# A change to a kernel

A Trainium2 kernel in raw Bass. Each change is traced through the code before it is run; then its result is given, and at the end why.

## The inputs

From the reference program:

~~~python
D_MODEL = 1024
BATCH = 1
SEQ = 512
DEPTH = 1
EPS = 1e-6
D_FF = 2816
FFN_RES_WEIGHT = 0.5
CONV_DIM = D_MODEL
CONV_K = 3
GLA_HEADS = 4
GLA_DK = D_MODEL // 2 // GLA_HEADS
GLA_DV = D_MODEL // GLA_HEADS
GLA_QK = GLA_HEADS * GLA_DK
GLA_V = GLA_HEADS * GLA_DV
GATE_RANK = 16
GATE_TAU = 16.0
CHUNK = 64
IN_SIZES = (CONV_DIM, CONV_DIM, CONV_DIM, GLA_QK, GLA_QK, GLA_V, GATE_RANK, GLA_V, D_MODEL, D_MODEL)
IN_COLS = sum(IN_SIZES)
SPLIT_POINTS = tuple(int(s) for s in np.cumsum(IN_SIZES)[:-1])
GRID_W = 64
NA_HEADS = 8
NA_HEAD_DIM = 64
NA_WIDTH = NA_HEADS * NA_HEAD_DIM
NA_ROWS = 8
NA_COLS = 16
RET_HEADS = 4
RET_QK_DIM = 64
RET_V_DIM = 2 * RET_QK_DIM
RET_QK_WIDTH = RET_HEADS * RET_QK_DIM
RET_V_WIDTH = RET_HEADS * RET_V_DIM
RET_CHUNK = 128
ROPE_BASE = 10000.0
MIX_WIDTH = NA_WIDTH + RET_V_WIDTH
IN_WIDTH = 3 * NA_WIDTH + 2 * RET_QK_WIDTH + 2 * RET_V_WIDTH
D_FF_2 = 4 * D_MODEL
NEG = -1e30
F32 = jnp.float32
_drawn_inputs = setup_inputs
def setup_inputs(seed=0):
    out = dict(first_inputs(seed))
    for name, value in second_inputs(seed + 1).items():
        if name != "x":
            out[name + "_2"] = value
    return out
def setup_inputs(seed=0):
    import zlib
    import numpy as np
    out = dict(_drawn_inputs(seed))
    spreads = {}
    factors = {'norm_ffn1_g': 3.689,
     'gate_b': 3.791,
     'gla_norm_g': 8.0,
     'norm_ffn2_g': 6.05,
     'na_rpb_2': 127.178,
     'ret_norm_gain_2': 18.836,
     'norm_mix_2': 3.119,
     'norm_mlp_2': 9.711,
     'norm_final_2': 19.085}
    for name, (base, spread) in spreads.items():
        noise = np.random.default_rng([zlib.crc32(name.encode()), seed]).standard_normal(out[name].shape)
        drawn = base * np.exp(spread * noise) if base else spread * noise
        out[name] = __import__('jax').numpy.asarray(drawn.astype(out[name].dtype))
    for name, factor in factors.items():
        out[name] = (out[name] * factor).astype(out[name].dtype)
    return out
~~~

## The kernel

This version passes the check below. Parts that the changes do not touch are left out, as marked.

~~~python
from contextlib import ExitStack
import numpy as np
import concourse.bass as bass
from concourse import mybir
ALU = mybir.AluOpType
ACT = mybir.ActivationFunctionType
AX_X = mybir.AxisListType.X
F32 = mybir.dt.float32
F32R = mybir.dt.float32r
I32 = mybir.dt.int32
P = 128
T = 512
D = 1024
KT = D // P
# ... lines 15 to 17 left out
KB = 1024
# ... lines 19 to 41 left out
    def add(self, ins):
        ins.then_inc(self.sem, 1)
        self.n += 1
# ... lines 45 to 51 left out
def _units():
    plan = []
    def add(name, n, k0, k1, banks):
        plan.append((name, n, k0, k1, banks))
# ... lines 56 to 63 left out
    def rows(name, count, banks, *inputs):
        U0[name] = len(plan)
        for i in range(count):
            for w in inputs:
                add(w, i, 0, 8, banks)
# ... lines 69 to 74 left out
    rows("glr", 1, 3, "w_glr")
    wide("v", "w_v", 2)
    rows("qk", 4, 3, "w_q", "w_k")
    rows("conv", 8, 3, "w_cc", "w_cu", "w_cb")
    rows("ga", 8, 3, "w_ga", "w_oc")
    rows("r", 8, 3, "w_r")
    rows("gb", 8, 3, "w_gb")
    rows("og", 8, 3, "w_og")
    rows("o", 8, 3, "w_o")
# ... lines 84 to 86 left out
    rows("rot", 2, 2, "w_rq", "w_rk")
    rows("nqk", 4, 2, "w_nq", "w_nk")
    rows("rg", 4, 2, "w_rg")
    rows("out2", 8, 7, "w_out2")
# ... lines 91 to 96 left out
    before, at, done = {}, 0, 0
# ... lines 98 to 110 left out
    return at - 1, before
_at, _before = _units()
NU = len(UNITS)
END = [(_at + i) % 7 for i in range(6)]
END_PREV = [[u for u in range(NU - 1) if BANK[u] == b][-1] for b in END]
def blocks(u):
    name, n, k0, k1 = UNITS[u]
    return 8 if k1 - k0 == 2 else k1 - k0
SEMS = [
    "raw0", "raw1", "raw2", "fd0", "fd1", "fd2", "fd3", "x0", "x1", "x2", "x3", "x4", "x5", "x6", "x7", "vec", "ident",
    "mixc", "gd", "rope", "nam", "rb0", "rb1", "vb0", "vb1", "vb2", "vb3", "out",
    "wh", "wl", "fh", "fl", "pe", "ev", "vo", "ao", "ones",
    "hh", "hl", "sq", "ss", "ah", "al", "nsum", "nm", "na", "r", "tsum", "r4m", "r4s", "rt", "rrow", "rrow2",
# ... lines 124 to 130 stand in the diff
]
def build(nc, dr, out):
    at = [int(nc.sbuf_base)]
    def sb(name, shape, dt=F32, off=None):
        nb = 4 * int(np.prod(shape[1:]))
        if off is None:
            off = (at[0] + 31) // 32 * 32
            at[0] = off + nb
        t = nc.alloc_sbuf_tensor_at(name, list(shape), dt, offset=off)
        return t, off
    X, _ = sb("X", [P, KT, T])
    Hhi, oHhi = sb("Hhi", [P, KT, T], F32R)
    Hlo, oHlo = sb("Hlo", [P, KT, T], F32R)
    Ahi, oAhi = sb("Ahi", [P, KT, T], F32R)
    Alo, oAlo = sb("Alo", [P, KT, T], F32R)
# ... lines 146 to 148 left out
    R, _ = sb("R", [P, T])
    SS, _ = sb("SS", [P, T])
    SS2, _ = sb("SS2", [P, T])
    TM = [sb(f"tm{i}", [P, T + 2])[0] for i in range(NTMP)]
    vec, _ = sb("vec", [P, NVEC])
    gfm, _ = sb("gfm", [P, 8])
    ident, _ = sb("ident", [P, P])
    ones, _ = sb("ones", [P, P])
    st, _ = sb("st", [P, 8, 16])
    rt, _ = sb("rt", [P, 16])
    rt2, _ = sb("rt2", [P, 16])
    small, _ = sb("small", [P, 108])
    M = (at[0] + 31) // 32 * 32
    VT, _ = sb("VT", [P, 4, D], off=M)
    MC, _ = sb("MC", [P, KT, T], off=M)
    QR, _ = sb("QR", [P, 4, T], off=M + 16 * KB)
    KR, _ = sb("KR", [P, 4, T], off=M + 24 * KB)
    O, _ = sb("O", [P, KT, T], off=M + 16 * KB)
    MGhi, _ = sb("MGhi", [P, KT, T], F32R, off=M + 16 * KB)
    QI, _ = sb("QI", [P, 4, T], off=M + 32 * KB)
    KS, _ = sb("KS", [P, 4, T], off=M + 40 * KB)
    SG, _ = sb("SG", [P, KT, T], off=M + 32 * KB)
    MGlo, _ = sb("MGlo", [P, KT, T], F32R, off=M + 32 * KB)
    KST, _ = sb("KST", [P, T], off=M + 48 * KB)
    ST, _ = sb("ST", [P, T], off=M + 50 * KB)
    STATE, _ = sb("STATE", [P, 4, 256], off=M + 52 * KB)
    QO, _ = sb("QO", [P, 2, 256], off=M + 56 * KB)
    KE, _ = sb("KE", [P, 2, 256], off=M + 58 * KB)
    SCM, _ = sb("SCM", [P, T], off=M + 60 * KB)
    CAU, _ = sb("CAU", [P, T], off=M + 62 * KB)
    EBD, _ = sb("EBD", [P, 4, 4, 8], off=M + 64 * KB)
    NQ, _ = sb("NQ", [P, 4, T], off=M)
    NK, _ = sb("NK", [P, 4, T], off=M + 8 * KB)
    VB, _ = sb("VB", [P, 8, T], off=M + 16 * KB)
    RB = [sb(f"RB{i}", [P, 2, BW], off=M + 32 * KB + 2304 * i)[0] for i in range(2)]
    NAM, _ = sb("NAM", [P, 3, 32], off=M + 37 * KB)
    RQ, _ = sb("RQ", [P, 2, T], off=M + 38 * KB)
    RK, _ = sb("RK", [P, 2, T], off=M + 42 * KB)
    RV, _ = sb("RV", [P, 4, T], off=M + 46 * KB)
    NV, _ = sb("NV", [P, 4, T], off=oAhi + 8 * KB)
    ROPE, _ = sb("ROPE", [P, 2, T], off=oAlo + 8 * KB)
    GD, _ = sb("GD", [P, GW], off=oAlo + 12 * KB)
    DG, _ = sb("DG", [P, 4, P], off=M + 54 * KB)
    KFB, _ = sb("KFB", [P, 2, 4, P], off=M + 56 * KB)
    RS, _ = sb("RS", [P, T], off=M + 62 * KB)
    SFB = [sb(f"SFB{h}", [P, 4, P], off=o)[0]
# ... lines 195 to 200 stand in the diff
    YH, _ = sb("YH", [P, 4, T], off=oAhi + 8 * KB)
    assert M + 64 * KB + 512 <= 229376, M
    PS = nc.alloc_psum_tensor("ps", [P, 8, 512], F32)
# ... lines 204 to 211 stand in the diff
    def f32(ap):
        return ap.bitcast(F32)
    def vc(name, i=0, n=1):
        return vec[:, VECO[name] + i:VECO[name] + i + n]
    def chunks(ap):
        return ap.rearrange("p (c t) -> p c t", t=C64)
    def four(ap):
        return ap.rearrange("p (c t) -> p c t", c=4)
    def osl(i):
        return 4 * (i % 2) + i // 2
    def src(u):
        name, n, k0, k1 = UNITS[u]
        return dr[name][n, :, k0:k1, :]
# ... lines 225 to 239 left out
    def sp_program(sp):
# ... lines 241 to 245 left out
        for u in range(1, NU):
# ... lines 247 to 253 left out
            cb = u - 2 - U0["rot"]
            if 0 <= cb < 4:
                for i in range(8):
                    sp.wait_ge(s["nvt"], i // 2 + 1)
# ... lines 258 to 263 left out
            sp.dma_start(out[i:i + 2, :, tc].rearrange("n p t -> p n t"), X[:, i:i + 2, tc]).then_inc(s["out"], 16)
        sp.wait_ge(s["out"], 16 * len(STORES))
    def pool_program(pool):
        pool.dma_start(vec[:, :], dr["vec"]).then_inc(s["vec"], 16)
        pool.dma_start(ident[:, :], dr["ident"]).then_inc(s["ident"], 16)
        def raw_bias(hp):
            for j in range(2):
                pool.dma_start(RB[hp % 2][:, j, :], dr["rpb"][2 * hp + j]).then_inc(s[f"rb{hp % 2}"], 16)
        pool.wait_ge(s["pe"], LAST2 + 1)
        raw_bias(0)
        raw_bias(1)
        pool.wait_ge(s["rvm"], 1)
        for t in range(4):
# ... lines 277 to 284 stand in the diff
            if p >= 4:
                pool.wait_ge(s["nat"], p - 2)
            for q in range(2):
                cb = (p + q) % 4
                pool.tensor_tensor(
                    s_tile(p, q).rearrange("p (h i j) -> p h i j", h=2, j=32),
                    RB[hp % 2][:, :, 16 + OFF[cb]:16 + OFF[cb] + 256].rearrange("p h (i j) -> p h i j", j=32),
                    NAM[:, PAT[cb], :].unsqueeze(1).unsqueeze(1).broadcast_to([P, 2, 8, 32]),
                    ALU.add).then_inc(s["ng"], 1)
            if p % 4 == 2 and hp < 2:
                pool.wait_ge(s["ng"], p + 2)
                raw_bias(hp + 2)
    def act_program(act):
        own = Own(act, s["ao"])
        def hi(u):
            if u >= NU:
                return
            n = 128 * blocks(u)
            act.wait_ge(s[f"raw{u % 3}"], 16 * (u // 3 + (u % 3 > 0)))
            if u >= 3:
                act.wait_ge(s["pe"], u - 2)
            act.activation(WH[u % 3][:, 0:n], RAW[u % 3][:, 0:n], ACT.Copy).then_inc(s["wh"], 1)
        def to_h(n, g):
            act.activation(Hhi[:, n, :], X[:, n, :], ACT.Copy, scale=g).then_inc(s["hh"], 1)
        def square(n):
            act.activation(SS[:, :] if n == 0 else TA[n % 2], X[:, n, :], ACT.Square).then_inc(s["sq"], 1)
        def rows(c, m, y, t):
            act.wait_ge(s["nm"], c)
            own.add(act.activation(y, m, ACT.Ln))
            own.wait()
            own.add(act.activation(y, y, ACT.Exp, scale=-0.5))
            own.wait()
            act.activation(t, y, ACT.Square).then_inc(s["na"], 1)
        def norm(c):
            act.preload_act_table_set(LN_SET)
            rows(c, TA[6], TA[7], TA[8])
# ... lines 321 to 323 left out
        def ffn(f, after):
# ... lines 325 to 327 left out
            for g, (a, b) in enumerate(FG):
                for j in range(a, b):
                    u = GU[f, g] + 2 * (j - a)
                    hi(u + 2)
# ... lines 332 to 335 left out
                    hi(u + 3)
# ... lines 337 to 340 left out
                    act.activation(Ahi[:, j - a, :], TA[6 + j % 2], ACT.Copy).then_inc(s["ah"], 1)
                for n in range(KT):
                    u = DN[f, g] + n
                    hi(u + 2)
# ... lines 345 to 350 left out
        def after2(n):
# ... lines 352 to 355 left out
            act.activation(SS2[:, :] if n == 0 else TA[2 + n % 2], X[:, n, :], ACT.Square,
# ... lines 357 to 365 left out
        def gla_mid(n):
            if n % 2 == 0:
                if 0 <= (n - 6) // 2 < 4:
                    rows(2 + (n - 6) // 2, TA[7], TA[8], TA[6])
# ... lines 370 to 399 left out
        hi(1)
# ... lines 401 to 408 left out
        hi(U0["glr"] + 2)
        for i in range(8):
# ... lines 411 to 413 left out
            hi(u + 2)
# ... lines 415 to 428 left out
        for n in range(32):
            u = U0["qk"] + n
            hi(u + 2)
            gla_mid(n)
            if n >= 8:
# ... lines 434 to 437 left out
                if j == 2:
                    act.wait_ge(s["cvr"], i + 1)
                    act.activation(Ahi[:, i, :], TA[1], ACT.Copy).then_inc(s["ah"], 1)
            gla_end(n)
        for i in range(8):
            u = U0["ga"] + 2 * i
            hi(u + 2)
            act.wait_ge(s["ev"], EVN[u])
            act.activation(TA[2 + i % 2], TA[i % 2], ACT.Sigmoid).then_inc(s["gas"], 1)
            hi(u + 3)
        for i in range(8):
            u = U0["r"] + i
            hi(u + 2)
# ... lines 451 to 453 left out
            act.activation(Ahi[:, i, :], TA[4 + i % 2], ACT.Copy).then_inc(s["ah"], 1)
        for i in range(8):
            u = U0["gb"] + i
            hi(u + 2)
            act.wait_ge(s["ev"], EVN[u])
            act.activation(SG[:, i, :], TA[i % 2], ACT.Sigmoid).then_inc(s["sgs"], 1)
        for i in range(8):
            hi(U0["og"] + i + 2)
            act.wait_ge(s["mgm"], i + 1)
            act.activation(MGhi[:, i, :], TA[2 + i % 2], ACT.Copy).then_inc(s["mgh"], 1)
        for n in range(KT):
            u = U0["o"] + n
            hi(u + 2)
# ... lines 467 to 474 left out
        for i in range(4):
            u = U0["nv"] + i
            hi(u + 2)
# ... lines 478 to 480 left out
            if i == 3:
                act.wait_ge(s["rt"], 2)
                for t in range(4):
# ... lines 484 to 487 left out
                    act.activation(NV[:, t, :], BK[3 + t][:, :], ACT.Copy, scale=rt[:, t:t + 1]).then_inc(s["nvt"], 1)
        act.preload_act_table_set(LN_SET)
        act.activation(L1, vc("dec", 0, 16), ACT.Exp).then_inc(s["lga"], 1)
        act.wait_ge(s["lgv"], 1)
        act.activation(LG, L2, ACT.Ln).then_inc(s["lga"], 1)
        act.wait_ge(s["lgv"], 2)
        own.add(act.activation(E128, LG[:, 12:16], ACT.Exp, scale=128.0))
        act.wait_ge(s["dgm"], 1)
        act.activation(DG[:, :, :], DG[:, :, :], ACT.Exp).then_inc(s["dg"], 1)
        for i in range(4):
            u = U0["rv"] + i
            hi(u + 2)
            if i == 3:
                for t in range(4):
# ... lines 502 to 505 left out
                    for h in range(4):
                        act.activation(RV[:, t, h * P:h * P + P], BK[3 + t][:, h * P:h * P + P], ACT.Copy,
                                       scale=rt[:, t:t + 1],
                                       accum_out=small[:, 24 + 4 * t + h:25 + 4 * t + h]).then_inc(s["rvt"], 1)
        def ret_x(hp):
            if hp > 0:
                act.wait_ge(s["rq"], 2 * hp)
            act.activation(XF[:, :], GD[:, P:2 * P], ACT.Exp, scale=LG[:, 8 + hp:9 + hp]).then_inc(s["rxf"], 1)
            act.activation(XB[:, :], GD[:, 2 * P:3 * P], ACT.Exp, scale=LG[:, 10 + hp:11 + hp]).then_inc(s["rxf"], 1)
        def ret_k(hp):
            ps = four(BK[7][:, :])
            act.wait_ge(s["rkt"], hp + 1)
            for j in range(2):
                for d, col in enumerate((127, 0)):
                    act.activation(KFB[:, j, :, 64 * d:64 * d + 64], ps[:, :, 64 * j:64 * j + 64], ACT.Copy,
# ... lines 521 to 527 stand in the diff
            if h == 0:
                for cb in range(4):
                    act.wait_ge(s[f"vb{cb}"], 128)
            act.wait_ge(s["ro"], h + 1)
            act.activation(YH[:, h, :], BK[RB_O[h]][:, :], ACT.Copy).then_inc(s["roa"], 1)
            act.activation(RT[RT_Q[h]], BK[RB_O[h]][:, :], ACT.Square).then_inc(s["roa"], 1)
        def na_e(p):
            for q in range(2):
                s3 = s_tile(p, q).rearrange("p (h k) -> p h k", h=2)
                nm, rs, ri = smalls(q)
                act.wait_ge(s["nmx"], p + q + 1)
                for j in range(2):
                    act.activation(s3[:, j, :], s3[:, j, :], ACT.Exp, bias=nm[:, j:j + 1],
                                   accum_out=rs[:, j:j + 1]).then_inc(s["nex"], 1)
        def na_t(p):
            act.wait_ge(s["nat"], p + 1)
            act.activation(PT[p % 3], BK[5][:, :], ACT.Copy).then_inc(s["ntc"], 1)
        def na_o(hp):
            act.wait_ge(s["nop"], hp + 1)
            act.activation(Ahi[:, hp, :].rearrange("p (r c q) -> p r c q", r=8, q=16),
                           BK[6][:, :].rearrange("p (c r q) -> p r c q", c=4, q=16), ACT.Copy).then_inc(s["nah"], 1)
        def rg_silu(i):
            act.wait_ge(s["ev"], EVN[U0["rg"] + i])
            act.activation(RT[RT_G[i]], RT[RT_G[i]], ACT.Silu).then_inc(s["rgs"], 1)
        def rg_out(i):
            act.wait_ge(s["rgo"], i + 1)
# ... lines 554 to 560 stand in the diff
                for q in range(4):
                    act.activation(o[32 * q:32 * q + 32, :], t[32 * (q ^ 1):32 * (q ^ 1) + 32, :],
                                   ACT.Copy).then_inc(s["rsw"], 1)
            if n in (1, 4):
                ret_x(n // 4)
            if n in (3, 5):
                ret_k(n // 5)
            if n == 4:
                ret_kv(0)
                ret_kv(1)
# ... lines 571 to 599 stand in the diff
        for g in range(4):
            for j in range(8):
                hi(MLP_UP[g] + j + 2)
                if g == 0 and j == 0:
                    norm(11)
                act.wait_ge(s["upv"], 8 * g + j + 1)
                act.activation(Ahi[:, j, :], TA[2 + j % 2], ACT.Copy).then_inc(s["ah"], 1)
            for n in range(KT - (g == 3)):
                u = MLP_DN[g] + n
                if g == 3 and n == 5:
                    act.preload_act_table_set(LN_SET)
                hi(u + 2)
                if g == 3:
                    act.wait_ge(s["ev"], EVN[u])
# ... lines 614 to 630 left out
    def dve_program(dve):
        own = Own(dve, s["vo"])
        def lo(u):
            if u >= NU:
                return
            n = 128 * blocks(u)
            dve.wait_ge(s["wh"], u)
            dve.tensor_tensor(WL[u % 3][:, 0:n], RAW[u % 3][:, 0:n], f32(WH[u % 3][:, 0:n]),
                              ALU.subtract).then_inc(s["wl"], 1)
        def to_h(base, n, g):
            dve.wait_ge(s["hh"], base + n + 1)
            dve.scalar_tensor_tensor(out=Hlo[:, n, :], in0=X[:, n, :], scalar=g, in1=f32(Hhi[:, n, :]),
                                     op0=ALU.mult, op1=ALU.subtract).then_inc(s["hl"], 1)
        def add_square(n, sq, ss):
            dve.wait_ge(s["sq"], sq + n + 1)
            if n > 0:
                dve.wait_ge(s["ss"], ss + n - 1)
                dve.tensor_tensor(SS[:, :], SS[:, :], TA[n % 2], ALU.add).then_inc(s["ss"], 1)
        def mean(c, m, n):
            dve.wait_ge(s["nsum"], c)
            dve.tensor_scalar(m, BK[7][:, :], 1.0 / n, EPS, ALU.mult, ALU.add).then_inc(s["nm"], 1)
# ... lines 652 to 681 left out
        def a_lo(base, j, src):
            dve.wait_ge(s["ah"], base + j + 1)
            dve.tensor_tensor(Alo[:, j, :], src, f32(Ahi[:, j, :]), ALU.subtract).then_inc(s["al"], 1)
        def ffn(f, after):
# ... lines 686 to 689 left out
            for g, (a, b) in enumerate(FG):
                for j in range(a, b):
                    u = GU[f, g] + 2 * (j - a)
                    lo(u + 2)
# ... lines 694 to 697 left out
                    lo(u + 3)
# ... lines 699 to 707 left out
                for n in range(KT):
                    u = DN[f, g] + n
                    lo(u + 2)
# ... lines 711 to 719 left out
        def after2(n):
            to_h(24, n, gfm[:, n:n + 1])
            dve.wait_ge(s["sq"], 24 + 2 * n + 2)
            if n > 0:
                dve.wait_ge(s["ss"], 21 + 2 * n - 2)
                dve.tensor_tensor(SS[:, :], SS[:, :], TA[n % 2], ALU.add).then_inc(s["ss"], 1)
                dve.tensor_tensor(SS2[:, :], SS2[:, :], TA[2 + n % 2], ALU.add).then_inc(s["ss"], 1)
        def gate(h):
# ... lines 728 to 731 left out
            own.add(dve.scalar_tensor_tensor(out=m, in0=z, scalar=0.0, in1=e1, op0=ALU.min, op1=ALU.subtract))
            own.wait()
            own.add(dve.tensor_tensor_scan(KS[:, h, :], SCM[:, :], m, 0.0, ALU.mult, ALU.add))
        def decays(h):
            b3 = chunks(KS[:, h, :])
            own.wait()
            dve.tensor_tensor(chunks(TA[0]), b3, b3[:, :, 31:32].broadcast_to([P, 8, C64]),
                              ALU.subtract).then_inc(s["dd"], 1)
            dve.tensor_tensor(chunks(TA[3]), b3[:, :, 63:64].broadcast_to([P, 8, C64]), b3,
                              ALU.subtract).then_inc(s["dd"], 1)
# ... lines 742 to 841 left out
        for n in range(KT):
            if n < 4:
                c = slice(256 * n, 256 * n + 256)
                dve.wait_ge(s["fh"], n + 1)
                dve.tensor_tensor(WL[0][:, c], RAW[0][:, c], f32(WH[0][:, c]), ALU.subtract).then_inc(s["fl"], 1)
            to_h(0, n, vc("g1", n))
        lo(1)
# ... lines 849 to 852 left out
        lo(U0["glr"] + 2)
        for i in range(8):
            lo(U0["v"] + i + 2)
# ... lines 856 to 867 left out
        for n in range(32):
            u = U0["qk"] + n
            lo(u + 2)
# ... lines 871 to 878 left out
        for i in range(8):
            u = U0["ga"] + 2 * i
            lo(u + 2)
            times_r(u, TA[i % 2])
            lo(u + 3)
# ... lines 884 to 886 left out
        for i in range(8):
            u = U0["r"] + i
            lo(u + 2)
# ... lines 890 to 896 left out
        for i in range(8):
            u = U0["gb"] + i
            lo(u + 2)
# ... lines 900 to 903 left out
        for i in range(8):
            u = U0["og"] + i
            lo(u + 2)
# ... lines 907 to 911 left out
            dve.tensor_tensor(MGlo[:, i, :], TA[2 + i % 2], f32(MGhi[:, i, :]), ALU.subtract).then_inc(s["mgl"], 1)
        for n in range(KT):
            u = U0["o"] + n
            lo(u + 2)
# ... lines 916 to 920 left out
        for i in range(4):
            lo(U0["nv"] + i + 2)
# ... lines 923 to 934 left out
            if i == 2:
                spread(4)
                dve.wait_ge(s["rrow2"], 1)
                own.add(dve.tensor_copy(SS2[:, :], BK[2][:, :]))
                own.wait()
        dve.wait_ge(s["lga"], 1)
        dve.tensor_scalar(L2, L1, -1.0, 1.0, ALU.mult, ALU.add).then_inc(s["lgv"], 1)
        dve.wait_ge(s["lgv"], 1)
# ... lines 943 to 949 left out
        dve.wait_ge(s["lga"], 2)
        own.wait()
        dve.tensor_tensor(LG, LG, L3, ALU.mult).then_inc(s["lgv"], 1)
        dve.wait_ge(s["lgv"], 2)
# ... lines 954 to 959 left out
        for h in range(4):
            grow = dve.scalar_tensor_tensor(out=DG[:, h, :], in0=GD[:, 0:P], scalar=L1[:, 4 + h:5 + h],
                                            in1=DG[:, h, :], op0=ALU.mult, op1=ALU.min)
            if h == 3:
                grow.then_inc(s["dgm"], 1)
        for i in range(4):
            lo(U0["rv"] + i + 2)
            for n in (2 * i, 2 * i + 1):
                own.add(dve.scalar_tensor_tensor(out=X[:, n, :], in0=X[:, n, :], scalar=vc("gf", n), in1=SS2[:, :],
                                                 op0=ALU.mult, op1=ALU.mult))
        dve.wait_ge(s["rvt"], 16)
        dve.tensor_scalar(small[:, 24:40], small[:, 24:40], 1.0 / P, None, ALU.mult).then_inc(s["rvm"], 1)
        def turn(n):
            t, o = TA[n % 2], TA[2 + n % 2]
            if n == 0:
                dve.wait_ge(s["rope"], 16)
            dve.wait_ge(s["rsw"], 4 * n + 4)
            own.add(dve.tensor_tensor(t, t, ROPE[:, 0, :], ALU.mult))
            own.add(dve.tensor_tensor(o, o, ROPE[:, 1, :], ALU.mult))
            own.wait()
# ... lines 980 to 988 stand in the diff
                                                 op0=ALU.mult, op1=ALU.add))
                back = dve.scalar_tensor_tensor(out=SFB[h][64:P, 1 - step, :], in0=SFB[h][64:P, 2 - step, :],
                                                scalar=E128[64:P, h:h + 1], in1=kv[64:P, 2 - step, :],
                                                op0=ALU.mult, op1=ALU.add)
                if step == 0:
                    own.add(back)
                    own.wait()
                else:
                    back.then_inc(s["rst"], 1)
        def ret_q(h):
            hs = slice(64 * (h % 2), 64 * (h % 2) + 64)
            dve.wait_ge(s["rot"], 1 + h // 2 * 2)
            dve.wait_ge(s["rxf"], h // 2 * 2 + 2)
            own.add(dve.tensor_tensor(four(QFB[h][0:64, :]), four(RQ[hs, h // 2, :]),
                                      XF[hs, :].unsqueeze(1).broadcast_to([64, 4, P]), ALU.mult))
            dve.tensor_tensor(four(QFB[h][64:P, :]), four(RQ[hs, h // 2, :]),
# ... lines 1005 to 1011 stand in the diff
            own.wait()
            dve.tensor_scalar(TA[6], BK[RB_O[h]][:, :], 1.0 / P, EPS, ALU.mult, ALU.add).then_inc(s["nm"], 1)
        def ret_y(h):
            own.add(newton(7 + h, TA[6], TA[7], TA[8])(TA[6]))
            own.wait()
            own.add(dve.tensor_tensor(YH[:, h, :], YH[:, h, :], TA[6], ALU.mult))
        def na_s(p):
            for q in range(2):
                s3 = s_tile(p, q).rearrange("p (h k) -> p h k", h=2)
                nm, rs, ri = smalls(q)
                dve.wait_ge(s["nsc"], p // 2 + 1)
                dve.wait_ge(s["ng"], p + q + 1)
                dve.tensor_tensor(s3, PS[:, 3:5, 256 * q:256 * q + 256], s3, ALU.add).then_inc(s["nsd"], 1)
                dve.wait_ge(s["nsd"], p + q + 1)
                dve.tensor_reduce(nm, s3, AX_X, ALU.max, negate=True).then_inc(s["nmx"], 1)
        def na_x(p):
            for q in range(2):
                s3 = s_tile(p, q).rearrange("p (h k) -> p h k", h=2)
                nm, rs, ri = smalls(q)
                dve.wait_ge(s["nex"], 2 * (p + q) + 2)
                own.add(dve.reciprocal(ri, rs))
                own.wait()
                own.add(dve.tensor_scalar(s3[:, 0, :], s3[:, 0, :], ri[:, 0:1], None, ALU.mult))
                dve.tensor_scalar(s3[:, 1, :], s3[:, 1, :], ri[:, 1:2], None, ALU.mult).then_inc(s["nxd"], 1)
        def na_o(hp):
            dve.wait_ge(s["nah"], hp + 1)
            dve.tensor_tensor(Alo[:, hp, :].rearrange("p (r c q) -> p r c q", r=8, q=16),
                              BK[6][:, :].rearrange("p (c r q) -> p r c q", c=4, q=16),
                              f32(Ahi[:, hp, :].rearrange("p (r c q) -> p r c q", r=8, q=16)),
                              ALU.subtract).then_inc(s["nal"], 1)
        def rg_out(i):
            g = RT[RT_G[i]]
            dve.wait_ge(s["rgs"], i + 1)
# ... lines 1045 to 1059 stand in the diff
                ret_kv(0)
                ret_kv(1)
                ret_s(0)
# ... lines 1063 to 1080 stand in the diff
                if n > 1:
                    dve.wait_ge(s["rot"], n - 1)
                dve.wait_ge(s["pe"], u + 1)
                dve.scalar_tensor_tensor(out=TA[n % 2], in0=BK[BANK[u]][:, :], scalar=0.125 if n % 2 else 1.0,
                                         in1=R[:, :], op0=ALU.mult, op1=ALU.mult).then_inc(s["ev"], 1)
            elif n < 12 and n % 2 == 0:
                dve.wait_ge(s["pe"], u + 1)
                dve.tensor_tensor(NQ[:, (n - 4) // 2, :].rearrange("p (c r q) -> p r c q", c=4, q=16),
                                  BK[BANK[u]][:, :].rearrange("p (r c q) -> p r c q", r=8, q=16),
                                  R[:, :].rearrange("p (r c q) -> p r c q", r=8, q=16), ALU.mult).then_inc(s["ev"], 1)
            elif n < 12:
                dve.wait_ge(s["pe"], u + 1)
                dve.scalar_tensor_tensor(out=NK[:, (n - 4) // 2, :], in0=BK[BANK[u]][:, :], scalar=0.125,
                                         in1=R[:, :], op0=ALU.mult, op1=ALU.mult).then_inc(s["ev"], 1)
            else:
# ... lines 1096 to 1111 stand in the diff
        for g in range(4):
            for j in range(8):
                u = MLP_UP[g] + j
                lo(u + 2)
                if g == 0 and j == 0:
                    norm(11, 5)
                times_r(u, TA[j % 2])
                dve.wait_ge(s["ev"], EVN[u])
                dve.scalar_tensor_tensor(out=TA[2 + j % 2], in0=TA[j % 2], scalar=0.0, in1=TA[j % 2], op0=ALU.max,
                                         op1=ALU.mult).then_inc(s["upv"], 1)
                dve.wait_ge(s["upv"], 8 * g + j + 1)
                a_lo(60 + 8 * g, j, TA[2 + j % 2])
            for n in range(KT - (g == 3)):
                u = MLP_DN[g] + n
                lo(u + 2)
# ... lines 1127 to 1165 left out
    def pe_program(pe):
        def unit(u, hi, lo, ready="", base=0, mid=None):
# ... lines 1168 to 1173 left out
            for k in range(nb):
# ... lines 1175 to 1181 left out
                pe.matmul(ps, wh[:, c], hi[:, k, :], start=(k == 0), stop=False)
                pe.matmul(ps, wh[:, c], lo[:, k, :], start=False, stop=False)
                last = pe.matmul(ps, wl[:, c], hi[:, k, :], start=False, stop=(k == nb - 1))
# ... lines 1185 to 1208 left out
        def ffn(f, ready):
            for g, (a, b) in enumerate(FG):
                for j in range(a, b):
                    u = GU[f, g] + 2 * (j - a)
                    if j == 0:
                        unit(u, Hhi, Hlo, "hl", 16 * f)
                        if f == 1:
                            pe.wait_ge(s["ss"], 21)
                            rows_sum(SS[:, :])
# ... lines 1218 to 1220 left out
                    if f == 0 and j == 0:
                        pe.wait_ge(s["ones"], 1)
                        pe.wait_ge(s["ss"], 7)
                        rows_sum(SS[:, :])
                for n in range(KT):
                    if n == 0:
                        unit(DN[f, g], Ahi, Alo, "al", 38 * f + a)
                    else:
                        unit(DN[f, g] + n, Ahi, Alo)
# ... lines 1230 to 1248 left out
        def rv_free(t):
            pe.wait_ge(s["nvt"], t + 1)
        def mix_steps(kk):
            if kk == 0:
                pe.wait_ge(s["ss"], 14)
                pe.wait_ge(s["nm"], 1)
                token_sums(0, SS, True)
# ... lines 1256 to 1268 left out
        def nv_steps(kk):
            if kk == 1:
                pe.wait_ge(s["ss"], 35)
                pe.wait_ge(s["nm"], 6)
                token_sums(0, SS, False)
                token_sums(4, SS2, True)
# ... lines 1275 to 1324 left out
        def gla_sums(h):
# ... lines 1326 to 1328 left out
            else:
                pe.wait_ge(s["nm"], 1 + h)
# ... lines 1331 to 1348 left out
        for i in range(8):
            unit(U0["ga"] + 2 * i, Hhi, Hlo)
            if i == 0:
                unit(U0["ga"] + 1, Ahi, Alo, "al", 22)
            else:
                unit(U0["ga"] + 2 * i + 1, Ahi, Alo)
# ... lines 1355 to 1358 left out
        unit(U0["og"], Ahi, Alo, "al", 30)
        for i in range(1, 8):
            unit(U0["og"] + i, Ahi, Alo)
# ... lines 1362 to 1366 left out
        wide("rv", 0, rv_free, rv_steps)
        def ret_k(hp):
            if hp == 0:
                pe.wait_ge(s["rot"], 2)
                pe.wait_ge(s["r"], 4)
            else:
                pe.wait_ge(s["rot"], 4)
                pe.wait_ge(s["rkd"], 4)
            for c in range(4):
                p = pe.transpose(BK[7][:, c * P:c * P + P], RK[:, hp, c * P:c * P + P], ident[:, :])
            p.then_inc(s["rkt"], 1)
        def ret_kv(hp):
            pe.wait_ge(s["rkd"], 4 * hp + 4)
# ... lines 1380 to 1388 stand in the diff
                p.then_inc(s["rkv"], 1)
# ... lines 1390 to 1397 stand in the diff
                    p = pe.matmul(BK[b][:, c * P:c * P + P], RK[hs, hp, c * P:c * P + P], RQ[hs, hp, c * P:c * P + P],
                                  start=True, stop=True)
# ... lines 1400 to 1415 stand in the diff
            pe.wait_ge(s["roa"], 2 * h + 2)
            pe.matmul(BK[RB_O[h]][:, :], ones[:, :], RT[RT_Q[h]], start=True, stop=True).then_inc(s["nsum"], 1)
        def na_s(p):
            hp = p // 4
# ... lines 1420 to 1426 stand in the diff
                cb = (p + q) % 4
                for j in (1, 0):
                    hs = slice(64 * j, 64 * j + 64)
                    o = pe.matmul(BK[3 + j][:, 256 * q:256 * q + 256], NQ[hs, hp, cb * P:cb * P + P],
                                  k3[hs, :, BS[cb]:BS[cb] + 32], start=True, stop=True)
            o.then_inc(s["nsc"], 1)
        def na_t(p):
            pe.wait_ge(s["nxd"], p + 1)
            if p == 0:
                pe.wait_ge(s["rst"], 3)
            else:
                pe.wait_ge(s["ntc"], p)
            for i in range(4):
                o = pe.transpose(BK[5][:, i * P:i * P + P], s_tile(p - p % 2, p % 2)[:, i * P:i * P + P], ident[:, :])
            o.then_inc(s["nat"], 1)
        def na_o(p):
            hp, cb = p // 4, p % 4
            pe.wait_ge(s["ntc"], p + 1)
# ... lines 1445 to 1451 stand in the diff
                for j in range(2):
                    o = pe.matmul(BK[6][64 * j:64 * j + 64, cb * P:cb * P + P],
                                  VB[:, 2 * cb + i, (2 * hp + j) * 64:(2 * hp + j) * 64 + 64],
                                  PT[p % 3][:, (2 * j + i) * P:(2 * j + i) * P + P], start=(i == 0), stop=(i == 1))
            if cb == 3:
                o.then_inc(s["nop"], 1)
        def ret_mid(n):
            if n in (3, 5):
                ret_k(n // 5)
            if n == 4:
                ret_kv(0)
# ... lines 1463 to 1469 stand in the diff
            if n == 10:
                ret_n(2)
                ret_o(3)
            if n == 11:
                ret_n(3)
            if n == 15:
                na_o(14)
                na_o(15)
        for n in range(16):
            p = 2 * (n - 7)
            unit(U0["rot"] + n, Hhi, Hlo, mid=lambda: ret_mid(n))
            if n == 4:
# ... lines 1482 to 1494 stand in the diff
            if 6 <= n < 14:
                na_s(p + 2)
        for n in range(KT):
            if n == 0:
                u = U0["out2"]
                pe.wait_ge(s["nal"], 4)
                unit(u, Ahi, Alo, "ral", -4)
            else:
                unit(U0["out2"] + n, Ahi, Alo)
        for g in range(4):
            for j in range(8):
                if g == 0 and j == 0:
                    unit(MLP_UP[0], Hhi, Hlo, "hl", 32)
                    pe.wait_ge(s["ss"], 42)
                    rows_sum(SS[:, :])
                else:
                    unit(MLP_UP[g] + j, Hhi, Hlo)
            for n in range(KT - (g == 3)):
                if n == 0:
                    unit(MLP_DN[g], Ahi, Alo, "al", 60 + 8 * g)
                else:
                    unit(MLP_DN[g] + n, Ahi, Alo)
        wh, wl = WH[(NU - 1) % 3], WL[(NU - 1) % 3]
        def products(h, k):
            ps, c, tc = BK[END[h]][:, 0:256], slice(k * P, k * P + P), slice(256 * h, 256 * h + 256)
            pe.matmul(ps, wh[:, c], Ahi[:, k, tc], start=(k == 0), stop=False)
            pe.matmul(ps, wh[:, c], Alo[:, k, tc], start=False, stop=False)
            return pe.matmul(ps, wl[:, c], Ahi[:, k, tc], start=False, stop=(k == 7))
# ... lines 1523 to 1540 left out
        for k in range(8):
            p = products(1, k)
            if k == 1:
                pe.wait_ge(s["ss"], 48)
                pe.wait_ge(s["ev"], EVN[END_PREV[2]])
                half_sums(0, 0, SS)
# ... lines 1547 to 1549 left out
            if k == 5:
                pe.wait_ge(s["ev"], EVN[END_PREV[3]])
                half_sums(1, 0, SS)
# ... lines 1553 to 1584 left out
def _layout(a):
# ... lines 1586 to 1607 left out
    for name, n in [("nq", 512), ("nk", 512), ("nv", 512), ("rq", 256), ("rk", 256), ("rv", 512), ("rg", 512)]:
# ... lines 1609 to 1630 left out
    at = 32 + (7 - r) * 32 + 15 - q - 16 + n
    m["rpb"] = np.ascontiguousarray(flat[:, at.reshape(P, BW)])
    return m
def _constants():
# ... lines 1635 to 1643 left out
    for p, cb in enumerate((0, 1, 3)):
        col = 16 * cb + qj
        key = [0, 8, 24, 32][cb] + kj
        lo = np.clip(col - 8, 0, 48)
        nam[p] = np.where((key >= lo) & (key < lo + 16), 0.0, -1e30)
# ... lines 1649 to 1669 left out
~~~

## The check

Each version is built for the chip and then run in the instruction-level simulator with its race detector on. The run must end, and the outputs must be finite and agree with the reference within bounds. A version can fail by a data race, a semaphore race, a deadlock, NaN or inf, wrong values, a read of memory that it has not written, or a refusal by the build. The simulator fills memory that was never written with NaN and refuses most reads of bytes that still belong to an earlier tile.

## Change 1, to the kernel above

~~~diff
--- before.py
+++ after.py
@@ -124,7 +124,7 @@
     "silu",
     "vmm", "vt", "gp", "gz", "ga", "dd", "de", "qd", "kd", "ktr", "kstc", "sc", "std", "kv", "kvs", "oo", "od", "osq",
     "oss", "cvu", "cvy", "cvr", "gas", "rsl", "rgm", "sgs", "mgm", "mgh", "mgl",
-    "nvt", "rvt", "rvm", "rvc", "lgv", "lga", "dgm", "dg", "rsw", "rot", "rkt", "rkd", "rxf", "rkv", "rkc", "rst", "rq", "rsc",
+    "nvt", "rvt", "rvm", "rvc", "lgv", "lga", "dgm", "dg", "rsw", "rot", "rkt", "rkd", "rxf", "rkv", "rkc", "rz", "rst", "rq", "rsc",
     "rsd", "ro", "roa", "rgs", "rgo", "rah", "ral", "ng", "nsc", "nsd", "nmx", "nex", "nxd", "nat", "ntc", "nop", "nah",
     "nal",
     "upv", "gfx", "eacc", "eq", "ex", "esum", "em", "ea", "ert", "erow", "est",
@@ -195,6 +195,8 @@
            for h, o in enumerate((M + 60 * KB, oAhi + 2 * KB, oAlo + 8 * KB, oAlo + 10 * KB))]
     QFB = [sb(f"QFB{h}", [P, T], off=o)[0]
            for h, o in enumerate((oAhi + 4 * KB, oAhi + 6 * KB, oAlo + 4 * KB, oAlo + 6 * KB))]
+    RS2, _ = sb("RS2", [P, T], off=oAlo)
+    RS3, _ = sb("RS3", [P, T], off=oAlo + 2 * KB)
     PT2, _ = sb("PT2", [P, T], off=oAhi + 6 * KB)
     XF, _ = sb("XF", [P, P], off=oAlo + 15 * KB)
     XB, _ = sb("XB", [P, P], off=oAlo + 15 * KB + 512)
@@ -204,8 +206,9 @@
     BK = [PS[:, i, :] for i in range(8)]
     TA = [t[:, 0:T] for t in TM]
     RT = [SS[:, :], SS2[:, :], RS[:, :]]
-    RT_S, RT_Q, RT_G = [1, 0, 0, 2], [2, 1, 1, 0], [2, 1, 0, 2]
-    RB_S, RB_O, RB_KV = [5, 4, 2, 6], [2, 7, 2, 7], [2, 6, 5, 6]
+    RET_S = [SS2[:, :], SS[:, :], RS2[:, :], RS3[:, :]]
+    RT_Q, RT_G = [2, 1, 2, 0], [1, 2, 0, 1]
+    RB_S, RB_O, RB_KV = [5, 4, 5, 4], [2, 7, 2, 7], [2, 6, 6, 5]
     PT = [TA[4], TA[5], PT2[:, :]]
     LG, L1, L2, L3 = (small[:, 40 + 16 * i:56 + 16 * i] for i in range(4))
     E128 = small[:, 104:108]
@@ -277,8 +280,11 @@
             pool.tensor_tensor(four(RV[:, t, :]), four(RV[:, t, :]),
                                small[:, 24 + 4 * t:28 + 4 * t].unsqueeze(2).broadcast_to([P, 4, P]),
                                ALU.subtract).then_inc(s["rvc"], 1)
+        for h in range(4):
+            if h == 2:
+                pool.wait_ge(s["rot"], 4)
+            pool.memset(SFB[h][:, 0:4:3, :], 0.0).then_inc(s["rz"], 1)
         pool.wait_ge(s["nam"], 16)
-        pool.wait_ge(s["rot"], 4)
         for p in range(0, 16, 2):
             hp = p // 4
             pool.wait_ge(s[f"rb{hp % 2}"], 32 * (hp // 2 + 1))
@@ -521,7 +527,7 @@
                                    scale=DG[:, 2 * hp + j, col:col + 1]).then_inc(s["rkd"], 1)
         def ret_kv(h):
             kv = four(BK[RB_KV[h]][:, :])
-            act.wait_ge(s["rkv"], h + 1)
+            act.wait_ge(s["rkv"], (1, 2, 4, 3)[h])
             act.activation(SFB[h][0:64, 1, :], kv[0:64, 0, :], ACT.Copy).then_inc(s["rkc"], 1)
             act.activation(SFB[h][64:P, 2, :], kv[64:P, 3, :], ACT.Copy).then_inc(s["rkc"], 1)
         def ret_o(h):
@@ -554,7 +560,8 @@
             act.activation(Ahi[:, 4 + i, :], RT[RT_G[i]], ACT.Copy).then_inc(s["rah"], 1)
         for n in range(16):
             u, p = U0["rot"] + n, 2 * (n - 7)
-            hi(u + 2)
+            if n <= 6:
+                hi(u + 2)
             if 0 < n <= 4:
                 t, o = TA[(n - 1) % 2], TA[2 + (n - 1) % 2]
                 act.wait_ge(s["ev"], EVN[u - 1])
@@ -571,29 +578,33 @@
             if n == 6:
                 ret_o(0)
                 ret_o(1)
-                ret_kv(2)
-                ret_kv(3)
-            if n in (7, 9, 10, 11):
-                rows(7 + (7, 9, 10, 11).index(n), TA[6], TA[7], TA[8])
+            if n in (7, 9, 11, 12):
+                rows(7 + (7, 9, 11, 12).index(n), TA[6], TA[7], TA[8])
             if n in (9, 10):
                 ret_o(n - 7)
+            if n > 12:
+                rg_silu(n - 13)
             if 7 <= n < 15:
                 na_t(p)
-                if n in (9, 11, 13):
-                    na_o((n - 9) // 2)
+            if n >= 6:
+                hi(u + 3)
+            if 7 <= n < 15:
                 na_t(p + 1)
+            if n in (9, 11, 13, 15):
+                na_o((n - 9) // 2)
+            if n == 6:
+                ret_kv(3)
+                ret_kv(2)
+            if n > 12:
+                rg_out(n - 13)
             if 6 <= n < 14:
                 na_e(p + 2)
-            if n == 15:
-                na_o(3)
-            if n > 12:
-                rg_silu(n - 13)
-                rg_out(n - 13)
         rg_silu(3)
         rg_out(3)
         for n in range(KT):
             u = U0["out2"] + n
-            hi(u + 2)
+            if n > 0:
+                hi(u + 2)
             act.wait_ge(s["ev"], EVN[u])
             to_h(n, vc("gl2", n))
             square(n)
@@ -980,9 +991,8 @@
             dve.tensor_tensor((RQ, RK)[n % 2][:, n // 2, :], t, o, ALU.add).then_inc(s["rot"], 1)
         def ret_kv(h):
             kv = four(BK[RB_KV[h]][:, :])
-            own.add(dve.memset(SFB[h][0:64, 0, :], 0.0))
-            own.add(dve.memset(SFB[h][64:P, 3, :], 0.0))
-            dve.wait_ge(s["rkc"], 2 * h + 2)
+            dve.wait_ge(s["rz"], h + 1)
+            dve.wait_ge(s["rkc"], 2 * (0, 1, 3, 2)[h] + 2)
             for step in range(2):
                 own.add(dve.scalar_tensor_tensor(out=SFB[h][0:64, 2 + step, :], in0=SFB[h][0:64, 1 + step, :],
                                                  scalar=E128[0:64, h:h + 1], in1=kv[0:64, 1 + step, :],
@@ -1005,7 +1015,7 @@
                               XB[hs, :].unsqueeze(1).broadcast_to([64, 4, P]), ALU.mult).then_inc(s["rq"], 1)
         def ret_s(h):
             dve.wait_ge(s["rsc"], h // 2 + 1)
-            dve.tensor_tensor(four(RT[RT_S[h]]), four(BK[RB_S[h]][:, :]),
+            dve.tensor_tensor(four(RET_S[h]), four(BK[RB_S[h]][:, :]),
                               DG[:, h, :].unsqueeze(1).broadcast_to([P, 4, P]), ALU.mult).then_inc(s["rsd"], 1)
         def ret_mean(h):
             dve.wait_ge(s["nsum"], 7 + h)
@@ -1045,15 +1055,16 @@
             own.wait()
             dve.scalar_tensor_tensor(out=g, in0=YH[:, i, :], scalar=vc("rg", i), in1=g,
                                      op0=ALU.mult, op1=ALU.mult).then_inc(s["rgo"], 1)
+        def rg_lo(i):
             dve.wait_ge(s["rgo"], i + 1)
             dve.wait_ge(s["rah"], i + 1)
-            dve.tensor_tensor(Alo[:, 4 + i, :], g, f32(Ahi[:, 4 + i, :]), ALU.subtract).then_inc(s["ral"], 1)
+            dve.tensor_tensor(Alo[:, 4 + i, :], RT[RT_G[i]], f32(Ahi[:, 4 + i, :]),
+                              ALU.subtract).then_inc(s["ral"], 1)
         dve.wait_ge(s["dg"], 1)
         for n in range(16):
             u, p = U0["rot"] + n, 2 * (n - 7)
-            lo(u + 2)
-            if 7 <= n < 15:
-                na_x(p)
+            if n <= 6:
+                lo(u + 2)
             if n in (2, 3):
                 ret_q(n - 2)
             if n == 5:
@@ -1063,18 +1074,24 @@
                 ret_s(1)
                 ret_q(2)
             if n == 6:
+                ret_s(2)
+                ret_s(3)
                 ret_q(3)
             if n == 7:
+                ret_mean(0)
+                ret_kv(3)
+            if n == 9:
+                ret_mean(1)
+            if n in (10, 12, 14):
+                na_o((n - 10) // 2)
+            if 7 <= n < 15:
+                na_x(p)
+            if n == 7:
                 ret_kv(2)
-                ret_kv(3)
-                ret_mean(0)
-            if n == 8:
-                ret_s(2)
-                ret_s(3)
-            if 9 <= n < 13:
-                ret_y(n - 9)
-                if n < 12:
-                    ret_mean(n - 8)
+            if n in (8, 9, 11, 12):
+                ret_y((8, 9, 11, 12).index(n))
+            if n in (10, 11):
+                ret_mean(n - 8)
             if n == 15:
                 na_o(3)
             if n < 4:
@@ -1096,16 +1113,20 @@
                 times_r(u, RT[RT_G[n - 12]])
             if 0 < n <= 4:
                 turn(n - 1)
-            if n in (9, 11, 13):
-                na_o((n - 9) // 2)
+            if n > 12:
+                rg_out(n - 13)
+            if n >= 6:
+                lo(u + 3)
+            if n > 12:
+                rg_lo(n - 13)
             if 6 <= n < 14:
                 na_s(p + 2)
-            if n > 12:
-                rg_out(n - 13)
         rg_out(3)
+        rg_lo(3)
         for n in range(KT):
             u = U0["out2"] + n
-            lo(u + 2)
+            if n > 0:
+                lo(u + 2)
             add_x(u, n)
             to_h(32, n, vc("gl2", n))
             add_square(n, 40, 35)
@@ -1380,9 +1401,9 @@
             if hp == 0:
                 pe.wait_ge(s["rvc"], 4)
             else:
-                pe.wait_ge(s["rsd"], 1)
+                pe.wait_ge(s["rsd"], 4)
                 pe.wait_ge(s["rst"], 2)
-            for h in (2 * hp, 2 * hp + 1):
+            for h in ((0, 1), (3, 2))[hp]:
                 for c in range(4):
                     p = pe.matmul(BK[RB_KV[h]][:, c * P:c * P + P], KFB[:, h % 2, c, :], RV[:, c, h * P:h * P + P],
                                   start=True, stop=True)
@@ -1390,8 +1411,7 @@
         def ret_s(hp):
             pe.wait_ge(s["rot"], 2 * hp + 2)
             if hp == 1:
-                pe.wait_ge(s["nm"], 7)
-                pe.wait_ge(s["rst"], 4)
+                pe.wait_ge(s["rsd"], 2)
             for c in range(4):
                 for j in range(2):
                     hs, b = slice(64 * j, 64 * j + 64), RB_S[2 * hp + j]
@@ -1400,16 +1420,16 @@
             p.then_inc(s["rsc"], 1)
         def ret_o(h):
             b = RB_O[h]
-            pe.wait_ge(s["rst"], h + 1)
+            pe.wait_ge(s["rst"], (1, 2, 4, 3)[h])
             pe.wait_ge(s["rq"], h + 1)
             pe.wait_ge(s["rsd"], h + 1)
             if h == 1:
                 pe.wait_ge(s["rkd"], 8)
-            if h == 3:
-                pe.wait_ge(s["nm"], 8)
+            if h > 1:
+                pe.wait_ge(s["nm"], 5 + h)
             for c in range(4):
                 tc = slice(c * P, c * P + P)
-                pe.matmul(BK[b][:, tc], RV[:, c, h * P:h * P + P], RT[RT_S[h]][:, tc], start=True, stop=False)
+                pe.matmul(BK[b][:, tc], RV[:, c, h * P:h * P + P], RET_S[h][:, tc], start=True, stop=False)
                 p = pe.matmul(BK[b][:, tc], SFB[h][:, c, :], QFB[h][:, tc], start=False, stop=True)
             p.then_inc(s["ro"], 1)
         def ret_n(h):
@@ -1420,7 +1440,7 @@
             k3 = NK[:, hp, :].rearrange("p (r c) -> p r c", c=64)
             pe.wait_ge(s["ev"], EVN[U0["nqk"] + 2 * hp + 1])
             if p == 0:
-                pe.wait_ge(s["rsd"], 2)
+                pe.wait_ge(s["rsd"], 4)
             else:
                 pe.wait_ge(s["nsd"], p)
             for q in range(2):
@@ -1445,7 +1465,7 @@
             if hp == 0:
                 pe.wait_ge(s[f"vb{cb}"], 128)
             if p == 0:
-                pe.wait_ge(s["rsd"], 4)
+                pe.wait_ge(s["rst"], 4)
             elif cb == 0:
                 pe.wait_ge(s["nal"], hp)
             for i in range(2):
@@ -1463,7 +1483,7 @@
             if n == 6:
                 ret_o(1)
                 ret_n(0)
-            if n == 7:
+            if n == 8:
                 ret_n(1)
             if n == 9:
                 ret_o(2)
@@ -1482,13 +1502,12 @@
                 ret_s(0)
             if n == 5:
                 ret_o(0)
+                ret_s(1)
             if n == 6:
                 ret_kv(1)
             if 7 <= n < 15:
                 na_t(p)
-                if n == 7:
-                    ret_s(1)
-                else:
+                if n > 7:
                     na_o(p - 2)
                     na_o(p - 1)
                 na_t(p + 1)
~~~

### Trace

1. Hunks in order.
- SEMS gains "rz".
- RS2 and RS3 are placed at oAlo and oAlo+2 KB.
- RT_S becomes RET_S; RT_Q, RT_G, RB_S and RB_KV change.
- Pool: four memsets of SFB slices 0 and 3 with "rz"; the `rot` 4 wait moves in front of h == 2.
- ACT: ret_kv waits on `rkv` (1,2,4,3); hi(u+3) from n = 6; rows, rg_silu, na_o, ret_kv(3)/(2) and rg_out are moved; hi is skipped at out2 n = 0.
- DVE: memsets removed, new `rz` and `rkc` waits, ret_s(2)/(3) moved to n = 6, rg_lo split off, lo(u+3), other calls moved.
- PE: ret_kv(1) runs h = 3 then 2; ret_s(1) moves to after unit 5; ret_n(1) moves to n = 8; waits change in ret_kv, ret_s, ret_o, na_s and na_o.

2. Do the RS2/RS3 bytes collide? They are Alo[:,0] and Alo[:,1]; QFB2/QFB3 start at +4 KB and SFB2/SFB3 at +8/+10 KB. DVE ret_s(2)/(3) write them at n = 6. PE reads them in ret_o(2) (n = 9) and ret_o(3) (n = 10). DVE na_o(0) writes Alo[:,0] at n = 10 behind `nah` 1, which is behind `nop` 1. That increment is on PE na_o(3), issued after unit 9's ret_o(2), and the Trainium skill (TensorE) says matmuls complete in program order. Alo[:,1] is written at n = 12 behind `nop` 2, from n = 11. The printed earlier Alo readers (the second ga units, the og units and the ffn down units) precede nv, rv and rot. The ordering holds.

3. SS/SS2/RS rotation.
- ret_s(0) fills SS2 and ret_s(1) fills SS.
- Squares go to RS, SS2, RS, SS. ACT square 1 overwrites SS2 after `ro` 2, so ret_o(0) has read it. Square 2 overwrites RS after `ro` 3, behind ret_n(0). Square 3 overwrites SS after `ro` 4, behind ret_o(1).
- The gates use SS2, RS, SS, SS2 at n = 12..15. DVE has by then passed `nsum` 8, 9 and 10 (ret_mean(1) at 9, (2) at 10, (3) at 11), which cover ret_n(1), (2), (3). Gate 3 reuses SS2 at n = 15, after rg_lo(0) at n = 13 waited `rah` 1.
No buffer is reused early.

4. SFB initialisation. `SFB[h][:, 0:4:3, :]` selects slices 0 and 3 on all partitions. ACT writes [0:64,1] and [64:P,2], disjoint bytes. DVE later overwrites [0:64,3] and [64:P,0], so it must come after Pool: `dve.wait_ge(s["rz"], h + 1)` gives 1, 2, 4, 3 for the order 0, 1, 3, 2. PE reads after `rst`, hence after the memset. fp32 memset of SBUF on Pool is legal. SFB2/SFB3 lie on ROPE; Pool waits `rot` 4, whose last increment is turn(3), the last ROPE reader. ACT's ret_kv(3) follows `rkv` 3, which follows `rsd` 4, raised by DVE after turn(3). SFB0 covers SCM and SFB1 covers Ahi[:,1]; Pool has passed `pe` LAST2+1 and `rvm` 1, well after the GLA scan and the og units. Could other left-out users of those bytes exist? The printed ones before nv, such as PE's ga and ffn down units, are behind that `pe` wait too. The s_tile writes still follow the same `rot` 4 wait.

5. State counts. PE raises `rkv` 1, 2 (h 0, 1), then 3 for h = 3 and 4 for h = 2; ACT waits 4 for h = 2 and 3 for h = 3. ACT's `rkc` is 6 after h = 3 and 8 after h = 2; DVE waits 2·2+2 = 6 and 2·3+2 = 8. DVE's `rst` is 3 after h = 3 and 4 after h = 2; ret_o(2) waits 4, ret_o(3) waits 3. All agree. Removing the two `own.add` memsets lowers Own's count with its increments, and the step 0 `own.wait()` still orders step 1.

6. PSUM banks.
- Banks 5/4: ret_s(0) to DVE `rsd` 2; ret_s(1) waits `rsd` 2. Then kv3 takes 5 behind `rsd` 4, and na_s(0) takes 3/4 behind `rsd` 4. na_t(0) takes 5 behind `rst` 3, which is kv3.
- Bank 6: kv1 to `rst` 2, then kv2, then na_o(0) behind `rst` 4.
- Bank 2: kv0 to `rst` 1, ret_o(0), ret_n(0) behind `roa` 2, ret_o(2) behind `nm` 7, ret_n(2).
- Bank 7: ret_k(1) to `rkd` 8, ret_o(1), ret_n(1) behind `roa` 4, ret_o(3) behind `nm` 8, ret_n(3).
ACT and DVE read one bank only in sequence (`rkc`, `nah`). No collision under the bank and quadrant rule.

7. Weight pipeline. At n = 6 ACT runs hi for rot+8 and rot+9, then +10 at n = 7, up to +18 = out2+2 at n = 15; out2 n = 0 skips and n = 1 gives out2+3. DVE's lo matches. Every unit appears once, in order. hi(u+3) waits `pe` u+1, meaning current unit u complete, so WH/WL of u are free.

8. Deadlock at n = 5 and 6. DVE at n = 5 does kv0, kv1, ret_s(0), ret_s(1), ret_q(2). PE then runs ret_o(0) and ret_s(1) (`rsc` 2), which DVE's ret_s(2) at n = 6 needs; PE had unit 5's weights from n = 3. Unit 6's mid needs `roa` 2, from ACT ret_o(0), which comes before hi(u+3). ret_kv(1) needs `rsd` 4, which DVE gives before lo(u+3). It closes.

9. n = 7. DVE: ret_mean(0) (`nsum` 7 from unit 6), ret_kv(3) (`rkc` 6), na_x(0), ret_kv(2). ACT: rows(7) on `nm` 7, na_t(0), hi(10), na_t(1), na_e(2). PE: unit 7, na_t(0) on `nxd` 1 and `rst` 3, na_t(1), na_s(2). DVE's lo(10) needs hi(10), which needs nat 1, already fed. No cycle.

10. n = 9 to 12. DVE ret_mean(1) at 9 takes `nsum` 8 from unit 8; ACT rows(8) follows, then ret_y(1). Unit 10's mid gives ret_n(2), needing `roa` 6 from ACT at n = 9; DVE ret_mean(2) at 10 follows; rows(9) and ret_y(2) at 11, before ret_mean(3) rewrites TA[6]; rows(10) and ret_y(3) at 12. DVE na_o(0), (1), (2) at 10, 12, 14 come after ACT's at 9, 11, 13 and before PE na_o(4), (8), (12) need `nal` 1, 2, 3 in the same trip.

11. n = 13 to 15. ACT rg_silu(0) needs gate 0's evict at n = 12. DVE rg_out(0) needs `rgs` 1; rg_lo(0) needs `rah` 1, which ACT gives after na_t(13) and na_o(2), both fed by DVE's earlier na_x(12). At n = 15 DVE's first step na_o(3) needs `nah` 4; ACT first does hi(out2+2), waiting for unit 15. Could unit 15 need DVE's evict 15? No: its bank's evict was n = 13 and its weights came at n = 12. ACT rg_out(2) then waits `rgo` 3, given after DVE's na_o(3) and evict 15. It drains. Writes of Ahi[:,4+i] follow `rgo`, so YH[i] has been read.

12. Forecast: no fault followed. The riskiest new access is Pool's strided memset beside ACT's unordered writes to slices 1 and 2: the bytes are disjoint, and `rz` orders the overlapping DVE writes. What remains is how the detector treats strided patterns and left-out users of low Alo. A pass is expected.

Verdict before the run: it passes the check (chance of passing: 83 in 100).

### Result

The version passed the check. It also gave the right result on a Trainium2 chip.

## Why change 1 passed

A near version failed with a data race:

~~~text
RaceCondition: Serialization hazard (Pool instruction with Q7 core 4 writing SBUF partitions 64-79 then Pool instruction with Q7 core 0 writing SBUF partitions 64-79): the earlier instruction is Pool instruction #15 and engine Pool is only synchronized with Pool instructions through #4 when the current instruction issues; two Q7 cores both reading, or both writing, the same 16 SBUF partitions at the same time can corrupt data and hang the Pool engine (seen on trn2 hardware). Make the Pool engine wait for the earlier instruction's completion before it issues the current one.
Earlier instruction:
[cut]
~~~

From that version to this one:

~~~diff
--- before.py
+++ after.py
@@ -284,6 +284,5 @@
             if h == 2:
                 pool.wait_ge(s["rot"], 4)
-            pool.memset(SFB[h][0:64, 0, :], 0.0).then_inc(s["rz"], 1)
-            pool.memset(SFB[h][64:P, 3, :], 0.0).then_inc(s["rz"], 1)
+            pool.memset(SFB[h][:, 0:4:3, :], 0.0).then_inc(s["rz"], 1)
         pool.wait_ge(s["nam"], 16)
         for p in range(0, 16, 2):
@@ -993,4 +992,5 @@
         def ret_kv(h):
             kv = four(BK[RB_KV[h]][:, :])
+            dve.wait_ge(s["rz"], h + 1)
             dve.wait_ge(s["rkc"], 2 * (0, 1, 3, 2)[h] + 2)
             for step in range(2):
@@ -1422,5 +1422,4 @@
             b = RB_O[h]
             pe.wait_ge(s["rst"], (1, 2, 4, 3)[h])
-            pe.wait_ge(s["rz"], 2 * h + 2)
             pe.wait_ge(s["rq"], h + 1)
             pe.wait_ge(s["rsd"], h + 1)
~~~

The place where this could most easily have broken is the core-to-partition map of Pool's zeroing. Cores count from the operand's start partition. The near version wrote `SFB[h][64:P, 3, :]`, so core 0 wrote partitions 64-79. The message pairs that with an earlier Pool instruction, #15, whose core 4 wrote the same partitions, with Pool waiting on nothing later than #4. The earlier one is likely the last full-height `pool.tensor_tensor` on `RV`; the message is cut and does not name it. The rule about two cores on the same 16 partitions comes from the message. The GPSIMD page adds that consecutive Pool instructions are no barrier between cores.

Now `pool.memset(SFB[h][:, 0:4:3, :], 0.0)` starts at 0, like the printed Pool compute around it, so each core keeps its own 16 partitions.

The wider memset also zeroes `[0:64, 3]` and `[64:P, 0]`, which DVE's second step writes. The split memsets did not touch those. `dve.wait_ge(s["rz"], h + 1)` therefore has to precede the second step; it stands before both and asks for 1, 2, 4, 3. PE's old `rz` wait is then covered through `rst`. ACT's early copies go to slices 1 and 2, outside the memset. Removing only the DVE wait was not run.

The trace in hindsight. Step 4 carried the verdict: it found the DVE overlap and the `rz` wait that orders it. It passed the memset as legal on Pool without asking which Q7 core writes which partitions, the point on which the near version failed, so the main risk was never closed.

One step is false. Step 11 says "ACT first does hi(out2+2)" at n = 15; `rg_silu(n - 13)`, that is rg_silu(2), comes first. It waits for the eviction made at n = 14, so the conclusion stands.

Step 4's "well after the GLA scan" and step 11's bank reuse rest on left-out lines. The pass settles step 12's doubts about strided patterns and users of low Alo for the simulator; the chip's right result is separate evidence.

To carry over. When work moves to Pool as instructions on a partition subrange, map Q7 cores from each operand's start partition and compare with the neighbouring Pool instructions not separated by a completion wait. If the range is widened to align the cores, recheck which other engines write the added bytes.
